# A change to a kernel

A Trainium2 kernel in raw Bass. Each change is traced through the code before it is run; then its result is given, and at the end why.

## The inputs

From the reference program:

~~~python
D_MODEL = 1024
BATCH = 1
SEQ = 1024
DEPTH = 2
N_MEM = 256
EPS = 1e-6
MLA_HEADS = 8
MLA_NOPE = 64
MLA_ROPE = 32
MLA_V = 64
MLA_Q_RANK = 256
MLA_KV_RANK = 128
ROPE_THETA = 10000.0
Q_BLOCK = 128
SSM_HEADS = 4
SSM_HEADDIM = 64
SSM_INNER = SSM_HEADS * SSM_HEADDIM
SSM_GROUPS = 2
SSM_STATE = 64
SSM_CONV = 4
SSM_CHUNK = 128
SSM_XBC = SSM_INNER + 2 * SSM_GROUPS * SSM_STATE
LRU_WIDTH = 256
LRU_BLOCKS = 4
LRU_BLOCK = LRU_WIDTH // LRU_BLOCKS
LRU_CONV = 4
LRU_C = 8.0
MEM_HEADS = 4
MEM_HEAD_DIM = D_MODEL // MEM_HEADS
D_FF = 4 * D_MODEL
MLA_OUT = MLA_HEADS * MLA_V
MIX_WIDTH = MLA_OUT + SSM_INNER + LRU_WIDTH
IN_SPLITS = (
    MLA_Q_RANK,
    MLA_KV_RANK,
    MLA_ROPE,
    SSM_INNER,
    SSM_INNER,
    SSM_GROUPS * SSM_STATE,
    SSM_GROUPS * SSM_STATE,
    SSM_HEADS,
    LRU_WIDTH,
    LRU_WIDTH,
)
D_IN_PROJ = sum(IN_SPLITS)
kernel_name = "hymba_mla_ssd_rglru_trunk"
~~~

The reference program's inputs, by name, type and shape:

~~~text
x: float32 [1, 1024, 1024]
mem: float32 [1, 256, 1024]
positions: int32 [1, 1024]
mix_norm_g: float32 [2, 1024]
w_in: float32 [2, 1024, 1700]
mla_q_norm_g: float32 [2, 256]
mla_kv_norm_g: float32 [2, 128]
mla_w_uq: float32 [2, 256, 768]
mla_w_ukv: float32 [2, 128, 1024]
mla_out_g: float32 [2, 512]
ssm_conv_w: float32 [2, 4, 512]
ssm_conv_b: float32 [2, 512]
ssm_dt_bias: float32 [2, 4]
ssm_a_log: float32 [2, 4]
ssm_d: float32 [2, 4]
ssm_norm_g: float32 [2, 256]
lru_conv_w: float32 [2, 4, 256]
lru_conv_b: float32 [2, 256]
lru_w_a: float32 [2, 4, 64, 64]
lru_b_a: float32 [2, 4, 64]
lru_w_i: float32 [2, 4, 64, 64]
lru_b_i: float32 [2, 4, 64]
lru_lambda: float32 [2, 256]
lru_out_g: float32 [2, 256]
w_out: float32 [2, 1024, 1024]
xattn_norm_g: float32 [2, 1024]
mem_norm_g: float32 [2, 1024]
w_mq: float32 [2, 1024, 1024]
w_mk: float32 [2, 1024, 1024]
w_mv: float32 [2, 1024, 1024]
w_mo: float32 [2, 1024, 1024]
mlp_norm_g: float32 [2, 1024]
w_mlp1: float32 [2, 1024, 4096]
w_mlp2: float32 [2, 4096, 1024]
final_norm_g: float32 [1024]
~~~

## The kernel

This version passes the check below. Parts that the changes do not touch are left out, as marked.

~~~python
from contextlib import ExitStack
import numpy as np
import concourse.bass as bass
from concourse import mybir
F32 = mybir.dt.float32
F32R = mybir.dt.float32r
I32 = mybir.dt.int32
ALU = mybir.AluOpType
ACT = mybir.ActivationFunctionType
AX = mybir.AxisListType
P = 128
DEPTH = 2
T = 1024
HT = 512
NBLK = T // P
D = 1024
DC = D // P
NMEM = 256
EPS = 1e-6
HEADS, NOPE, ROPE, DV = 8, 64, 32, 64
DQ = NOPE + ROPE
QR, KVR = 256, 128
SH, SP_, SN, SG = 4, 64, 64, 2
SI = SH * SP_
LW = 256
# ... lines 26 to 55 left out
TWO_PI = (6.28125, 0.0019350051879882812, 3.019916e-07)
class Chain:
    def __init__(self, eng, sem):
        self.eng, self.sem, self.n = eng, sem, 0
# ... lines 60 to 66 left out
def trunk(nc, xT, memT, posb, ropec, small, final_g, wt, wv, wh, lruw, outT):
    ctx = ExitStack()
    base = 16512
    K = 1024
    def at(name, offset, shape, dt=F32):
        return nc.alloc_sbuf_tensor_at(name, shape, dt, offset=base + offset, align_bytes=4)
    def sem(name):
        return ctx.enter_context(nc.semaphore(name))
    with ctx:
        A, B, RAW = 32 * K, 96 * K, 160 * K
# ... lines 77 to 79 left out
        CST = G2 + 8256
        x = at("x", 0, [P, DC, T])
        hA = at("hA", A, [P, 2, DC, T], F32R)
        hB = at("hB", B, [P, 2, DC, T], F32R)
        hm = at("hm", A, [P, 2, FFB // P, T], F32R)
        qT = [at("qT0", A, [P, T]), at("qT1", B + 24 * K, [P, T])]
        kT = [at("kT0", A + 4 * K, [P, T]), at("kT1", B + 28 * K, [P, T])]
        q_tmp = at("q_tmp", A + 8 * K, [P, T])
        chunk = at("chunk", A + 12 * K, [P, 4, P])
        v_tok = at("v_tok", A + 16 * K, [P, NBLK, HEADS * DV])
        y_mla = at("y_mla", A + 32 * K, [P, NBLK, HEADS * DV])
        prob = at("prob", A + 48 * K, [P, 2, T])
# ... lines 92 to 96 left out
        gt_s = at("gt_s", B + 32 * K, [P, 2, T])
# ... lines 98 to 111 left out
        sq = at("sq", G1 + 8 * K, [P, T])
# ... lines 113 to 122 left out
        cos_s = at("cos_s", G2, [P, T])
        sin_s = at("sin_s", G2 + 4 * K, [P, T])
        mem_s = at("mem_s", G2, [P, DC, NMEM])
        xprob = at("xprob", G2, [P, 2, XH, NMEM])
        ident = at("ident", CST, [P, P])
# ... lines 128 to 130 left out
        state = at("state", CST + 2048, [P, 2, SP_])
        sm = at("sm", CST + 2560, [P, NSM])
        o = CST + 2560 + 4 * NSM
        dtt = at("dtt", o, [P, NBLK, SH])
        att = at("att", o + 128, [P, NBLK, SH])
# ... lines 136 to 139 left out
        mx = at("mx", o + 340, [P, 2, 4])
        nmx = at("nmx", o + 372, [P, 2, 4])
        rsum = at("rsum", o + 404, [P, 2, 4])
        rinv = at("rinv", o + 436, [P, 2, 4])
        aneg = at("aneg", o + 468, [P, SH])
        spt = at("spt", o + 484, [P, 2, 2])
        epsc = at("epsc", o + 500, [P, 1])
# ... lines 147 to 178 stand in the diff
                pool.memset(epsc[:, :], EPS)
                for m in (tri_le, tri_gt, future):
                    pool.memset(m[:, :], 1.0)
                pool.memset(ident[:, :], 0.0).then_inc(cst, 1)
                pool.wait_ge(cst, 1)
                pool.affine_select(out=ident[:, :], in_=ident[:, :], compare_op=ALU.not_equal, fill=1.0,
# ... lines 185 to 187 left out
                pool.affine_select(out=tri_gt[:, :], in_=tri_gt[:, :], compare_op=ALU.is_gt, fill=0.0,
                                   base=0, pattern=[[-1, P]], channel_multiplier=1)
                pool.affine_select(out=future[:, :], in_=future[:, :], compare_op=ALU.is_gt, fill=0.0,
                                   base=0, pattern=[[1, P]], channel_multiplier=-1).then_inc(cst, 1)
# ... lines 192 to 233 stand in the diff
                pe.wait_ge(p_sum, 1)
                for b in range(2):
                    last = pe.matmul(ps[:, 0, b:b + 1], msq[:, 0, b * P:(b + 1) * P], ones[:, 0:1], start=True, stop=True)
                last.then_inc(p_mm, 1)
                pe.wait_ge(p_sum, 2)
                for b in range(2):
                    last = pe.matmul(ps[:, 1, b * P:(b + 1) * P], rcol[:, b:b + 1].to_broadcast([P, P]), ident[:, :],
                                     start=True, stop=True)
                last.then_inc(p_mm, 1)
        first = sem("layer_first")
        ld_small, ld_wv, ld_wh, ld_lru, ld_rope, ld_mem = (
            sem(n) for n in ("ld_small", "ld_wv", "ld_wh", "ld_lru", "ld_rope", "ld_mem"))
        raw_ready = [sem(f"raw_ready{i}") for i in range(2)]
        raw_free = [sem(f"raw_free{i}") for i in range(2)]
        w_ready = [sem(f"w_ready{i}") for i in range(2)]
        t_ready = [sem(f"t_ready{i}") for i in range(2)]
        t_free = [sem(f"t_free{i}") for i in range(2)]
        chv, cha = sem("chain_v"), sem("chain_a")
        h_hi, h_lo = sem("h_hi"), sem("h_lo")
        sum_ready, col_ready, root_ready, rcol_ready, bc_ready, bc_done = (
            sem(n) for n in ("sum_ready", "col_ready", "root_ready", "rcol_ready", "bc_ready", "bc_done"))
        sq_ready, sq_used = sem("sq_ready"), sem("sq_used")
        sp_a, sp_v = sem("softplus_a"), sem("softplus_v")
        act_done = sem("act_done")
        conv_done = sem("conv_done")
        gate_ps, gate_done, lru_a, lru_v, lru_xr = (sem(n) for n in ("gate_ps", "gate_done", "lru_a", "lru_v", "lru_xr"))
        dt_ps, prep = sem("dt_ps"), sem("prep")
        v_ps, v_done = sem("v_ps"), sem("v_done")
        q_ps, k_ps, q_act, q_dve, k_act = (sem(n) for n in ("q_ps", "k_ps", "q_act", "q_dve", "k_act"))
        s_ps, s_max, s_exp, pt_ps, pt_sb, o_ps, o_done = (
            sem(n) for n in ("s_ps", "s_max", "s_exp", "pt_ps", "pt_sb", "o_ps", "o_done"))
# ... lines 265 to 271 stand in the diff
            sem(n) for n in ("xs_ps", "xs_max", "xs_exp", "xp_n", "xpt_ps", "xpt_sb", "xo_ps", "xo_hi", "xo_lo"))
        hm_t, hm_sq, hm_hi, hm_lo, hm_used = (sem(n) for n in ("hm_t", "hm_sq", "hm_hi", "hm_lo", "hm_used"))
        last_sem = sem("layer_last")
        SCALE = 1.0 / float(np.sqrt(DQ))
        XSCALE = 1.0 / float(np.sqrt(XD))
        N_MIX, N_CQ, N_CKV, N_LRU, N_SSM0, N_SSM1, N_XA, N_MLP = range(8)
        def g(name, i=0, n=1):
            return sm[:, SM[name] + i:SM[name] + i + n]
        def stat(t, i):
            return t[:, (i // 4) % 2, i % 4:i % 4 + 1]
        with nc.Fori(0, DEPTH) as layer:
            with nc.Block() as block:
                @block.sync
                def _(sp):
                    sp.dma_start(sm[:, :], small[layer, :, :]).then_inc(ld_small, 16)
                    def load_pair(i, tile):
                        for s in range(2):
                            sp.wait_ge(raw_free[s], i + 1)
                            sp.dma_start(raw[:, s, :], wt[layer, tile + s, :, :]).then_inc(raw_ready[s], 16)
                    load_pair(0, 0)
                    sp.dma_start(lw_s[:, :, :, :], lruw[layer, :, :, :, :]).then_inc(ld_lru, 16)
                    sp.dma_start(wv_s[:, :], wv[layer, :, :]).then_inc(ld_wv, 16)
                    with sp.Fori(1, R_OUT) as i:
# ... lines 295 to 302 stand in the diff
                        sp.wait_ge(k_ps, h * 2)
                        sp.dma_start(wh_s[:, :], wh[layer, h, :, :]).then_inc(ld_wh, 16)
                    sp.wait_ge(k_ps, 2 * HEADS)
                    sp.dma_start(wh_s[:, :], wh[layer, HEADS - 1, :, :]).then_inc(ld_wh, 16)
                    sp.wait_ge(q_dve, 3 * (HEADS + 1))
                    sp.dma_start(mem_s[:, :, :], memn_d).then_inc(ld_mem, 16)
# ... lines 309 to 311 left out
                def _(pool):
                    for s in range(2):
                        pool.sem_inc(raw_free[s], 1)
                    def split(r, s, used, n):
# ... lines 316 to 323 left out
                        pool.sem_inc(raw_free[s], 1)
# ... lines 325 to 358 left out
                def _(pe):
# ... lines 360 to 374 left out
                    def pair(r, u, rhs, cols=T, hooks=None):
                        for s in range(2):
                            pe.wait_ge(w_ready[s], r * 2 + 2)
                            pe.wait_ge(t_free[s], u + 1)
                            tile3(s, s, rhs, cols=cols, hooks=hooks if s == 0 else None).then_inc(t_ready[s], 1)
                    def of(h):
                        return lambda part, k, c, n: h[:, part, k, c:c + n]
                    def stats(i, src):
                        pe.wait_ge(sum_ready, i + 1)
                        if i:
                            pe.wait_ge(bc_done, i)
                        for b in range(NBLK):
                            last = pe.matmul(ps[:, 7, b:b + 1], src[:, b * P:(b + 1) * P], ones[:, 0:1], start=True, stop=True)
                        last.then_inc(col_ready, 1)
                        pe.wait_ge(rcol_ready, i + 1)
                        for b in range(NBLK):
                            last = pe.matmul(ps[:, 4 + b // 4, (b % 4) * P:(b % 4 + 1) * P],
                                             rcol[:, b:b + 1].to_broadcast([P, P]), ident[:, :], start=True, stop=True)
                        last.then_inc(bc_ready, 1)
                    def lru_gates(ch):
                        pe.wait_ge(lru_xr, ch + 1)
                        if ch == 0:
                            pe.wait_ge(bc_done, N_CKV + 1)
# ... lines 398 to 409 left out
                    stats(N_MIX, ss)
                    with pe.Fori(1, 3) as i:
                        pair(i, i, of(hA))
                    stats(N_CQ, sq)
                    stats(N_CKV, lr[:, 1, :])
                    pair(3, 3, of(hA))
# ... lines 416 to 429 stand in the diff
                    for b in range(NBLK):
                        if b >= 4:
                            pe.wait_ge(v_done, b - 3)
# ... lines 433 to 439 stand in the diff
                        for k in range(2):
                            last = pe.matmul(ps[:, 7, :], wq[:, k, :], cq_s[:, k, half * HT:(half + 1) * HT],
                                             start=(k == 0), stop=(k == 1))
                        last.then_inc(q_ps, 1)
                    def q_read(head, n):
                        pe.wait_ge(q_act, head * 2 + n)
                        pe.wait_ge(q_dve, head * 3 + n)
# ... lines 447 to 449 left out
                    def side(i, h):
# ... lines 451 to 473 left out
                        elif i == 6:
                            pe.wait_ge(m_exp, h * 2 + 2)
                            pe.wait_ge(m_ck, h + 1)
                            pe.matmul(ps[:, 7, 0:P], chunk[0:SN, 2, :], chunk[0:SN, 3, :],
                                      start=True, stop=True).then_inc(m_row, 1)
# ... lines 479 to 488 stand in the diff
                                rows = slice(gr * SN, (gr + 1) * SN)
                                for hh in range(2):
                                    dst = ps[hh * SP_:(hh + 1) * SP_, 7, gr * P:(gr + 1) * P]
                                    pe.matmul(dst, xd[:, 2 * gr + hh, :], sw[:, gr, hh, :], start=True, stop=False)
                                    pe.matmul(dst, state[rows, hh, :], ce[rows, hh, :], start=False, stop=True)
                                    last = pe.matmul(ps[rows, 7, 2 * P + hh * SP_:2 * P + (hh + 1) * SP_], bd[:, gr, hh, :],
                                                     xd[:, 2 * gr + hh, :], start=True, stop=True)
                                if gr == 0:
# ... lines 497 to 502 stand in the diff
                            w = min(4, i + 1 - j) * P
                            last = pe.matmul(ps[:, 2 * (m % 2) + j // 4, 0:w], qT[par][0:DQ, i * P:(i + 1) * P],
                                             kT[par][0:DQ, j * P:j * P + w], start=True, stop=True)
# ... lines 506 to 513 left out
                    def output(m, n, h):
                        pe.wait_ge(pt_sb, n + 1)
                        pe.wait_ge(o_done, n)
# ... lines 517 to 530 left out
                    pe.wait_ge(q_dve, 3)
                    scores(0)
                    with pe.Fori(0, HEADS // 2) as hp:
                        for m in range(2 * NBLK):
                            i, h, n = m % NBLK, hp * 2 + m // NBLK, hp * 16 + m
                            if i == NBLK - 1:
# ... lines 537 to 548 stand in the diff
                    pe.wait_ge(m_fin, HEADS)
                    stats(N_SSM0, sq)
                    stats(N_SSM1, ss)
                    pe.wait_ge(mix_v, NBLK)
# ... lines 553 to 634 left out
                    with pe.Fori(0, NFB) as b:
# ... lines 636 to 647 left out
                        pe.sem_inc(hm_used, 1)
                @block.scalar
                def _(act):
                    link = Chain(act, cha)
                    def softplus_a(i, v, e, l):
                        act.wait_ge(sp_v, 2 * i + 1)
                        link(act.activation(e, v, ACT.Abs))
                        link(act.activation(e, e, ACT.Exp, scale=-1.0))
                        act.activation(l, e, ACT.Ln, bias=ones[:, 0:1]).then_inc(sp_a, 1)
                    def root_of(i, width):
                        act.wait_ge(col_ready, i + 1)
                        act.activation(root[:, :], ps[:, 7, 0:8], ACT.Sqrt, bias=epsc[:, 0:1], scale=1.0 / width)\
                            .then_inc(root_ready, 1)
                    def keep_rstd(i):
                        act.wait_ge(bc_ready, i + 1)
# ... lines 663 to 668 stand in the diff
                            act.wait_ge(sq_used, k)
                        act.activation(sq[:, :], x[:, k, :], ACT.Square).then_inc(sq_ready, 1)
                    link(act.activation(aneg[:, :], g("a_log", 0, SH), ACT.Exp))
                    softplus_a(0, spt[:, 0, :], spt[:, 1, :], c8[:, 0, :])
                    root_of(N_MIX, D)
# ... lines 674 to 679 stand in the diff
                    def lru_act(ch):
                        for gate in range(2):
                            act.wait_ge(gate_ps, 2 * ch + gate + 1)
                            if gate == 0 and ch:
                                act.wait_ge(lru_v, 2 * ch)
                            act.activation(lr[:, gate, :], banks(4 + 2 * gate), ACT.Sigmoid,
                                           bias=g(("b_a", "b_i")[gate], ch)).then_inc(gate_done, 1)
                        act.wait_ge(gate_done, 2 * ch + 2)
                        link(act.activation(lr[:, 2, :], lr[:, 0, :], ACT.Exp, scale=c8[:, 1, ch:ch + 1]))
                        act.activation(lr[:, 0, :], lr[:, 0, :], ACT.Tanh, scale=c8[:, 0, ch:ch + 1]).then_inc(lru_a, 1)
                        act.wait_ge(lru_v, 2 * ch + 1)
                        act.activation(lr[:, 3, :], lr[:, 3, :], ACT.Sqrt, scale=2.0).then_inc(lru_a, 1)
                    lru_act(0)
                    for ch in range(2):
                        act.wait_ge(t_free[ch], 4 + 2)
# ... lines 695 to 704 stand in the diff
                    def keep_q(par, head, half):
                        act.wait_ge(q_ps, head * 2 + half + 1)
                        act.activation(qT[par][0:NOPE, half * HT:(half + 1) * HT], ps[0:NOPE, 7, :],
                                       ACT.Copy).then_inc(q_act, 1)
                    def keep_k(par, head, half):
# ... lines 710 to 712 left out
                    def probs(m, n):
# ... lines 714 to 717 left out
                        act.activation(prob[:, m % 2, 0:w], banks(2 * (m % 2))[:, 0:w], ACT.Exp,
                                       bias=stat(nmx, m), scale=SCALE, accum_out=stat(rsum, m)).then_inc(s_exp, 1)
# ... lines 720 to 724 left out
                    with act.Fori(0, HEADS // 2) as hp:
                        for m in range(2 * NBLK):
                            i, par = m % NBLK, m // NBLK
# ... lines 728 to 737 left out
                            if i == 3:
                                act.wait_ge(m_tr, h)
                                act.activation(chunk[:, :, :], xbc[:, :, bass.ds(h * P, P)], ACT.Copy).then_inc(m_ck, 1)
                            act.wait_ge(pt_ps, n + 1)
                            if m:
                                act.wait_ge(o_ps, n - 1)
                            act.activation(probT[:, m % 2, 0:(i + 1) * P], banks(4)[:, 0:(i + 1) * P],
# ... lines 745 to 751 stand in the diff
                        src = (z_s[:, 0, :], z_s[:, 1, :], gt_s[:, 0, :], gt_s[:, 1, :])[j]
                        if j == 0:
                            act.wait_ge(bc_done, N_SSM1 + 1)
                        act.activation(hB[:, 0, 4 + j, :], src, ACT.Copy).then_inc(mix_hi, 1)
# ... lines 756 to 762 left out
                    def residual_act(i, u, hdst, gain, done):
                        for s in range(2):
# ... lines 765 to 770 left out
                            act.activation(sq[:, :], x[:, m, :],
                                           ACT.Square).then_inc(sq_ready, 1)
# ... lines 773 to 778 left out
                    for half in range(2):
# ... lines 780 to 785 left out
                        act.activation(xv[:, :, half * HT:(half + 1) * HT], ps[:, 6:8, :], ACT.Copy).then_inc(mv_done, 1)
                    def xexp(i):
                        act.wait_ge(xs_max, i + 1)
                        for hd in range(XH):
                            ins = act.activation(xprob[:, i % 2, hd, :],
                                                 ps[:, 2 * (i % 2) + hd // 2, (hd % 2) * NMEM:(hd % 2 + 1) * NMEM],
                                                 ACT.Exp, bias=nmx[:, i % 2, hd:hd + 1], scale=XSCALE,
                                                 accum_out=rsum[:, i % 2, hd:hd + 1])
                        ins.then_inc(xs_exp, 1)
# ... lines 795 to 823 left out
                def _(dve):
# ... lines 825 to 828 left out
                    def softplus_v(i, out, v, e, l):
                        dve.wait_ge(sp_a, i + 1)
                        n = out.shape[-1]
                        u, w = (sq[:, 128:128 + n], sq[:, 192:192 + n])
                        link(dve.tensor_scalar(u, e, 1.0, None, ALU.add))
                        link(dve.tensor_scalar(w, u, -1.0, None, ALU.add))
                        link(dve.tensor_tensor(w, e, w, ALU.subtract))
                        link(dve.reciprocal(u, u))
                        link(dve.tensor_tensor(w, w, u, ALU.mult))
                        link(dve.tensor_tensor(w, w, l, ALU.add))
                        link(dve.scalar_tensor_tensor(out, v, 0.0, w, ALU.max, ALU.add))
                        return out
                    def rcol_of(i):
                        dve.wait_ge(root_ready, i + 1)
                        dve.reciprocal(rcol[:, :], root[:, :]).then_inc(rcol_ready, 1)
                    dve.wait_ge(ld_small, 16)
                    for k in range(DC):
                        dve.wait_ge(h_hi, k + 1)
                        dve.scalar_tensor_tensor(hA[:, 1, k, :], x[:, k, :], g("mix_g", k),
                                                 hA[:, 0, k, :].bitcast(F32), ALU.mult, ALU.subtract).then_inc(h_lo, 1)
                    link(dve.memset(ss[:, :], 0.0))
                    for k in range(DC):
                        dve.wait_ge(sq_ready, k + 1)
                        dve.tensor_tensor(ss[:, :], ss[:, :], sq[:, :], ALU.add).then_inc(sq_used, 1)
                        dve.wait_ge(sq_used, k + 1)
                    dve.sem_inc(sum_ready, 1)
                    link(dve.tensor_scalar(spt[:, 0, :], g("lam", 0, 2), -1.0, None, ALU.mult))
                    dve.sem_inc(sp_v, 1)
# ... lines 857 to 859 left out
                    dve.sem_inc(sp_v, 1)
# ... lines 861 to 863 left out
                    dve.wait_ge(bc_done, N_MIX + 1)
                    def take(t, out):
                        s, u = t % 2, t // 2
                        dve.wait_ge(t_ready[s], u + 1)
                        dve.tensor_tensor(out, banks(2 * s), rs[:, :], ALU.mult).then_inc(t_free[s], 1)
                        dve.wait_ge(t_free[s], u + 2)
                    def conv(t, out, w, b):
                        take(t, stage[:, 3:3 + T])
                        link(dve.tensor_scalar(out, stage[:, 3:3 + T], w[3], b, ALU.mult, ALU.add))
                        for k in (2, 1, 0):
                            ins = dve.scalar_tensor_tensor(out, stage[:, k:k + T], w[k], out, ALU.mult, ALU.add)
                            if k:
# ... lines 876 to 881 stand in the diff
                    link(dve.tensor_tensor(lr[:, 0, :], cq_s[:, 1, :], cq_s[:, 1, :], ALU.mult))
                    link(dve.tensor_tensor(sq[:, :], sq[:, :], lr[:, 0, :], ALU.add))
                    dve.sem_inc(sum_ready, 1)
                    take(T_CKV, ckv_s[:, :])
                    link(dve.tensor_tensor(lr[:, 1, :], ckv_s[:, :], ckv_s[:, :], ALU.mult))
                    dve.sem_inc(sum_ready, 1)
                    take(T_MISC, ss[:, :])
                    for ch in range(2):
                        conv(T_XR + ch, xr_s[:, ch, :], [g("lru_cw", 4 * ch + k) for k in range(4)], g("lru_cb", ch))
                        dve.sem_inc(lru_xr, 1)
                    rcol_of(N_CQ)
                    dve.wait_ge(bc_ready, N_CQ + 1)
                    for k in range(2):
                        last = dve.scalar_tensor_tensor(cq_s[:, k, :], cq_s[:, k, :], g("q_g", k), banks(4), ALU.mult, ALU.mult)
                    last.then_inc(bc_done, 1)
                    rcol_of(N_CKV)
                    dve.wait_ge(bc_ready, N_CKV + 1)
                    dve.scalar_tensor_tensor(ckv_s[:, :], ckv_s[:, :], g("kv_g"), banks(4), ALU.mult, ALU.mult)\
                        .then_inc(bc_done, 1)
                    for ch in range(2):
                        take(T_GT + ch, gt_s[:, ch, :])
                    def lru_dve(ch):
                        r_, i_, a_, d_ = (lr[:, j, :] for j in range(4))
                        dve.wait_ge(lru_a, 2 * ch + 1)
# ... lines 906 to 908 left out
                        dve.sem_inc(lru_v, 1)
                        link(dve.tensor_tensor(i_, i_, xr_s[:, ch, :], ALU.mult))
                        dve.wait_ge(lru_a, 2 * ch + 2)
                        link(dve.tensor_tensor(i_, i_, d_, ALU.mult))
                        link(dve.tensor_tensor_scan(d_, a_, i_, 0.0, ALU.mult, ALU.add))
                        dve.wait_ge(act_done, ch + 1)
                        link(dve.tensor_tensor(gt_s[:, ch, :], gt_s[:, ch, :], d_, ALU.mult))
                        dve.sem_inc(lru_v, 1)
                    lru_dve(0)
                    for ch in range(2):
                        take(T_Z + ch, z_s[:, ch, :])
                    lru_dve(1)
                    link(dve.tensor_tensor(sq[:, :], gt_s[:, 0, :], gt_s[:, 0, :], ALU.mult))
                    link(dve.tensor_tensor(lr[:, 3, :], gt_s[:, 1, :], gt_s[:, 1, :], ALU.mult))
                    link(dve.tensor_tensor(sq[:, :], sq[:, :], lr[:, 3, :], ALU.add))
                    dve.sem_inc(sum_ready, 1)
# ... lines 925 to 952 stand in the diff
                        cols = slice(half * HT, (half + 1) * HT)
                        dve.wait_ge(q_ps, head * 2 + half + 1)
# ... lines 955 to 963 stand in the diff
                        src = banks(2 * (m % 2))
                        link(dve.scalar_tensor_tensor(src[:, i * P:(i + 1) * P], future[:, :], NEG,
                                                      src[:, i * P:(i + 1) * P], ALU.mult, ALU.add))
                        link(dve.tensor_reduce(stat(mx, m), src[:, 0:(i + 1) * P], AX.X, ALU.max))
                        dve.tensor_scalar(stat(nmx, m), stat(mx, m), -SCALE, None, ALU.mult).then_inc(s_max, 1)
                    def head_out(m, n, h):
                        dve.wait_ge(o_ps, n + 1)
                        link(dve.reciprocal(stat(rinv, m), stat(rsum, m)))
                        dve.tensor_scalar(y_mla[:, m % NBLK, bass.ds(h * DV, DV)], ps[:, 6, 0:DV],
                                          stat(rinv, m), None, ALU.mult).then_inc(o_done, 1)
                    def ssm_step(i, h):
                        if i == 3:
# ... lines 976 to 978 left out
                            dve.sem_inc(m_aU, 1)
                        elif i == 5:
                            dve.wait_ge(m_exp, h * 2 + 2)
                            for gr in range(SG):
                                rows = slice(gr * SN, (gr + 1) * SN)
                                ins = dve.tensor_tensor(ce[rows, :, :],
# ... lines 985 to 987 left out
                        elif i == 6:
                            dve.wait_ge(m_cb, h + 1)
                            dve.tensor_tensor(cbm[:, :, :], ps[:, 7, 0:2 * P].rearrange("p (g t) -> p g t", g=SG),
                                              tri_le[:, :].unsqueeze(1).to_broadcast([P, SG, P]), ALU.mult).then_inc(m_op, 1)
                            dve.wait_ge(m_op, h * 3 + 1)
                            dve.tensor_tensor(sw[:, :, :, :], cbm[:, :, :].unsqueeze(2).to_broadcast([P, SG, 2, P]),
                                              EL[:, :, :].rearrange("p (g a) t -> p g a t", g=SG), ALU.mult).then_inc(m_op, 1)
                            dve.wait_ge(m_tr, h + 1)
# ... lines 996 to 998 left out
                            dve.tensor_tensor(bd[:, :, :, :],
# ... lines 1000 to 1002 left out
                                              .to_broadcast([P, SG, 2, SN]), ALU.mult).then_inc(m_op, 1)
                        elif i == 7:
# ... lines 1005 to 1012 left out
                            for gr in range(SG):
                                ins = dve.scalar_tensor_tensor(xs_s[:, gr, bass.ds(h * P, P)], xs_s[:, gr, bass.ds(h * P, P)],
                                                               g("d_skip", gr), ps[:, 7, gr * P:(gr + 1) * P],
                                                               ALU.mult, ALU.add)
                            link(ins)
                            dve.tensor_tensor(z_s[:, :, bass.ds(h * P, P)], z_s[:, :, bass.ds(h * P, P)],
# ... lines 1019 to 1024 stand in the diff
                        for m in range(2 * NBLK):
                            i, par = m % NBLK, m // NBLK
                            h, n = hp * 2 + par, hp * 16 + m
                            row_max(m + 1, n + 1)
                            if m:
# ... lines 1030 to 1035 stand in the diff
                    dve.wait_ge(m_fin, HEADS)
                    link.restart()
                    dve.tensor_tensor(sq[:, :], z_s[:, 0, :], z_s[:, 0, :], ALU.mult).then_inc(sum_ready, 1)
                    dve.tensor_tensor(ss[:, :], z_s[:, 1, :], z_s[:, 1, :], ALU.mult).then_inc(sum_ready, 1)
                    for i, n in ((0, N_SSM0), (1, N_SSM1)):
                        rcol_of(n)
# ... lines 1042 to 1051 stand in the diff
                        dve.tensor_scalar(y_mla[:, b, :], y_mla[:, b, :], rcol[:, b:b + 1], None, ALU.mult).then_inc(mix_v, 1)
                    for j in range(4):
                        src = (z_s[:, 0, :], z_s[:, 1, :], gt_s[:, 0, :], gt_s[:, 1, :])[j]
# ... lines 1055 to 1063 left out
                    def residual(i, u, hdst, gain, done):
                        for s in range(2):
# ... lines 1066 to 1068 left out
                            dve.tensor_tensor(xm, banks(2 * s), xm, ALU.add).then_inc(t_free[s], 1)
# ... lines 1070 to 1075 left out
                            dve.tensor_tensor(ss[:, :], ss[:, :], sq[:, :], ALU.add).then_inc(sq_used, 1)
                            dve.wait_ge(sq_used, m + done + 1)
                    link(dve.memset(ss[:, :], 0.0))
                    for i in range(DC // 2):
                        residual(i, U_OUT, hA, "xattn_g", DC)
                        if i == 0:
                            dve.wait_ge(ld_mem, 16)
                            for k in range(DC):
                                ins = dve.tensor_scalar(mem_s[:, k, :], mem_s[:, k, :], g("mem_g", k), None, ALU.mult)
                            link(ins)
                            dve.sem_inc(mg_v, 1)
                    dve.sem_inc(sum_ready, 1)
# ... lines 1088 to 1091 left out
                    dve.wait_ge(bc_done, N_XA + 1)
# ... lines 1093 to 1150 left out
        with nc.Block() as block:
# ... lines 1152 to 1179 left out
            def _(dve):
                for k in range(DC):
                    dve.wait_ge(f_a, k + 1)
                    if k == 0:
                        dve.tensor_copy(ss[:, :], sq[:, :]).then_inc(f_v, 1)
                    else:
                        dve.tensor_tensor(ss[:, :], ss[:, :], sq[:, :], ALU.add).then_inc(f_v, 1)
# ... lines 1187 to 1191 left out
                dve.sem_inc(f_v, 1)
# ... lines 1193 to 1201 left out
def kernel(**inputs):
# ... lines 1203 to 1206 left out
    i = {k: _np.asarray(v) for k, v in inputs.items()}
    L = DEPTH
    xT = i["x"][0].T.reshape(DC, P, T).transpose(1, 0, 2)
# ... lines 1210 to 1219 stand in the diff
    w_in = _np.concatenate([w[:, :, C_CQ:C_CQ + QR], w[:, :, C_CKV:C_CKV + KVR], misc,
                            w[:, :, C_XR:C_XR + LW], w[:, :, C_GT:C_GT + LW], w[:, :, C_Z:C_Z + SI],
                            w[:, :, C_XS:C_XS + SI + 2 * SG * SN]], axis=2)
    w1 = _tiles(i["w_mlp1"]).reshape(L, NFB, 4, P, TILE)
    w2 = _tiles(i["w_mlp2"], rows=FFB, cols=2 * P).reshape(L, NFB, 4, P, TILE)
    mlp = _np.concatenate([w1, w2], axis=2).reshape(L, -1, P, TILE)
# ... lines 1226 to 1271 left out
~~~

## The check

Each version is built for the chip and then run in the instruction-level simulator with its race detector on. The run must end, and the outputs must be finite and agree with the reference within bounds. A version can fail by a data race, a semaphore race, a deadlock, NaN or inf, wrong values, a read of memory that it has not written, or a refusal by the build. The simulator fills memory that was never written with NaN and refuses most reads of bytes that still belong to an earlier tile.

## Change 1, to the kernel above

~~~diff
--- before.py
+++ after.py
@@ -147,32 +147,32 @@
         ps = ctx.enter_context(nc.psum_tensor("ps", [P, 8, HT], F32))
         def banks(b, n=2):
             return ps[:, b:b + n, :].rearrange("p b t -> p (b t)")
-        rope_d = nc.dram_tensor("rope_tables", [2, P, T], F32, kind="Internal").ap()
+        rope_d = nc.dram_tensor("rope_tables", [P, T], F32, kind="Internal").ap()
         memn_d = nc.dram_tensor("memory_normed", [P, DC, NMEM], F32, kind="Internal").ap()
-        ld0, cst, pv, pa, pm, pst, p_sum, p_mm = (
-            sem(n) for n in ("ld0", "constants", "pre_chain", "pre_act", "pre_dve", "pre_store", "pre_sum", "pre_mm"))
+        ld_m, ld_p, ld_x, cst, pv, pa, pm, pst, p_sum, p_mm = (
+            sem(n) for n in ("ld_memory", "ld_positions", "ld_x", "constants", "pre_chain", "pre_act", "pre_dve",
+                             "pre_store", "pre_sum", "pre_mm"))
         with nc.Block() as block:
             pos_i = at("pos_i", A, [P, T], I32)
             posf = at("posf", A + 4 * K, [P, T])
             ang = at("ang", A + 8 * K, [P, T])
             turn = at("turn", A + 12 * K, [P, T])
             red = at("red", A + 16 * K, [P, T])
-            tab = at("tab", A + 20 * K, [P, 2, T])
-            rc = at("rc", A + 28 * K, [P, 2])
+            rc = at("rc", A + 28 * K, [P, 3])
             msq = at("msq", A + 32 * K, [P, DC, NMEM])
-            memp = at("memp", A + 40 * K, [P, DC, NMEM])
+            memp = at("memp", B, [P, DC, NMEM])
+            tab = at("tab", B + 20 * K, [P, T])
             @block.sync
             def _(sp):
-                sp.dma_start(pos_i[:, :], posb).then_inc(ld0, 16)
-                sp.dma_start(rc[:, :], ropec).then_inc(ld0, 16)
-                sp.dma_start(memp[:, :, :], memT).then_inc(ld0, 16)
-                sp.dma_start(x[:, :, :], xT).then_inc(ld0, 16)
+                sp.dma_start(memp[:, :, :], memT).then_inc(ld_m, 16)
+                sp.dma_start(rc[:, :], ropec).then_inc(ld_p, 16)
+                sp.dma_start(pos_i[:, :], posb).then_inc(ld_p, 16)
+                for k in range(DC):
+                    sp.dma_start(x[:, k, :], xT[:, k, :]).then_inc(ld_x, 16)
                 sp.wait_ge(pa, 2)
-                sp.dma_start(rope_d.rearrange("a p t -> p a t"), tab[:, :, :]).then_inc(pst, 16)
-                sp.wait_ge(pm, 3)
+                sp.dma_start(rope_d, tab[:, :]).then_inc(pst, 16)
+                sp.wait_ge(pm, 2)
                 sp.dma_start(memn_d, memp[:, :, :]).then_inc(pst, 16)
-                sp.wait_ge(pst, 32)
-                sp.wait_ge(ld0, 64)
             @block.gpsimd
             def _(pool):
                 pool.memset(ones[:, :], 1.0)
@@ -192,42 +192,36 @@
             @block.vector
             def _(dve):
                 link = Chain(dve, pv)
-                dve.wait_ge(ld0, 64)
+                dve.wait_ge(ld_m, 16)
+                link(dve.tensor_tensor(msq[:, :, :], memp[:, :, :], memp[:, :, :], ALU.mult))
+                for w in (4, 2, 1):
+                    link(dve.tensor_tensor(msq[:, 0:w, :], msq[:, 0:w, :], msq[:, w:2 * w, :], ALU.add))
+                dve.sem_inc(p_sum, 1)
+                dve.wait_ge(ld_p, 32)
                 link(dve.tensor_copy(posf[:, :], pos_i[:, :]))
                 link(dve.tensor_scalar(ang[:, :], posf[:, :], rc[:, 0:1], None, ALU.mult))
-                for half, quarter in ((0, 0.25), (1, 0.0)):
-                    link(dve.tensor_scalar(turn[:, :], ang[:, :], float(1 / (2 * np.pi)), quarter, ALU.mult, ALU.add))
-                    link(dve.tensor_scalar(turn[:, :], turn[:, :], 12582912.0, None, ALU.add))
-                    link(dve.tensor_scalar(turn[:, :], turn[:, :], -12582912.0, None, ALU.add))
-                    if half:
-                        dve.wait_ge(pa, 1)
-                    link(dve.scalar_tensor_tensor(red[:, :], turn[:, :], -TWO_PI[0], ang[:, :], ALU.mult, ALU.add))
-                    link(dve.scalar_tensor_tensor(red[:, :], turn[:, :], -TWO_PI[1], red[:, :], ALU.mult, ALU.add))
-                    link(dve.scalar_tensor_tensor(red[:, :], turn[:, :], -TWO_PI[2], red[:, :], ALU.mult, ALU.add))
-                    if not half:
-                        link(dve.tensor_scalar(red[:, :], red[:, :], float(np.pi / 2), None, ALU.add))
-                    link(dve.tensor_scalar(red[:, :], red[:, :], 3.1415925, -3.1415925, ALU.min, ALU.max))
-                    dve.sem_inc(pm, 1)
-                link(dve.tensor_tensor(msq[:, :, :], memp[:, :, :], memp[:, :, :], ALU.mult))
-                for c in range(1, DC):
-                    link(dve.tensor_tensor(msq[:, 0, :], msq[:, 0, :], msq[:, c, :], ALU.add))
-                dve.sem_inc(p_sum, 1)
-                dve.wait_ge(pa, 3)
+                dve.wait_ge(pa, 1)
                 link(dve.reciprocal(rcol[:, 0:2], root[:, 0:2]))
                 dve.sem_inc(p_sum, 1)
+                link(dve.tensor_scalar(turn[:, :], ang[:, :], float(1 / (2 * np.pi)), rc[:, 1:2], ALU.mult, ALU.add))
+                link(dve.tensor_scalar(turn[:, :], turn[:, :], 12582912.0, None, ALU.add))
+                link(dve.tensor_scalar(turn[:, :], turn[:, :], -12582912.0, None, ALU.add))
+                link(dve.scalar_tensor_tensor(red[:, :], turn[:, :], -TWO_PI[0], ang[:, :], ALU.mult, ALU.add))
+                link(dve.scalar_tensor_tensor(red[:, :], turn[:, :], -TWO_PI[1], red[:, :], ALU.mult, ALU.add))
+                link(dve.scalar_tensor_tensor(red[:, :], turn[:, :], -TWO_PI[2], red[:, :], ALU.mult, ALU.add))
+                link(dve.tensor_scalar(red[:, :], red[:, :], rc[:, 2:3], None, ALU.add))
+                link(dve.tensor_scalar(red[:, :], red[:, :], 3.1415925, -3.1415925, ALU.min, ALU.max))
+                dve.sem_inc(pm, 1)
                 dve.wait_ge(p_mm, 2)
-                for c in range(DC):
-                    last = dve.tensor_tensor(memp[:, c, :], memp[:, c, :], ps[:, 1, 0:NMEM], ALU.mult)
-                last.then_inc(pm, 1)
+                dve.tensor_tensor(memp[:, :, :], memp[:, :, :],
+                                  ps[:, 1, 0:NMEM].unsqueeze(1).to_broadcast([P, DC, NMEM]), ALU.mult).then_inc(pm, 1)
             @block.scalar
             def _(act):
-                for half in range(2):
-                    act.wait_ge(pm, half + 1)
-                    act.activation(tab[:, half, :], red[:, :], ACT.Sin).then_inc(pa, 1)
-                    act.wait_ge(pa, half + 1)
                 act.wait_ge(cst, 2)
                 act.wait_ge(p_mm, 1)
                 act.activation(root[:, 0:2], ps[:, 0, 0:2], ACT.Sqrt, bias=epsc[:, 0:1], scale=1.0 / D).then_inc(pa, 1)
+                act.wait_ge(pm, 1)
+                act.activation(tab[:, :], red[:, :], ACT.Sin).then_inc(pa, 1)
             @block.tensor
             def _(pe):
                 pe.wait_ge(cst, 2)
@@ -265,7 +259,6 @@
         m_ck, m_aU, m_dec, m_exp, m_row, m_cb, m_tr, m_op, m_y, m_fin = (
             sem(n) for n in ("m_ck", "m_aU", "m_dec", "m_exp", "m_row", "m_cb", "m_tr", "m_op", "m_y", "m_fin"))
         mix_a, mix_v, mix_ps, mix_hi, mix_lo = (sem(n) for n in ("mix_a", "mix_v", "mix_ps", "mix_hi", "mix_lo"))
-        mix_sum = sem("mix_sum")
         mg_v, mg_hi, mg_lo = sem("mg_v"), sem("mg_hi"), sem("mg_lo")
         mv_ps, mv_done = sem("mv_ps"), sem("mv_done")
         xs_ps, xs_max, xs_exp, xp_n, xpt_ps, xpt_sb, xo_ps, xo_hi, xo_lo = (
@@ -295,8 +288,9 @@
                         load_pair(i, 2 * i)
                     sp.wait_ge(conv_done, 6)
                     sp.wait_ge(gate_done, 4)
-                    sp.dma_start(cos_s[:, :], rope_d[0, :, :]).then_inc(ld_rope, 16)
-                    sp.dma_start(sin_s[:, :], rope_d[1, :, :]).then_inc(ld_rope, 16)
+                    sp.wait_ge(pst, 32)
+                    sp.dma_start(cos_s[NOPE:P, :], rope_d[0:NOPE, :]).then_inc(ld_rope, 16)
+                    sp.dma_start(sin_s[NOPE:P, :], rope_d[NOPE:P, :]).then_inc(ld_rope, 16)
                     load_pair(R_OUT, 2 * R_OUT)
                     sp.dma_start(wh_s[:, :], wh[layer, 0, :, :]).then_inc(ld_wh, 16)
                     with sp.Fori(1, HEADS) as h:
@@ -416,14 +410,14 @@
                     lru_gates(0)
                     pair(4, 4, of(hA))
                     lru_gates(1)
-                    with pe.Fori(5, 7) as i:
-                        pair(i, i, of(hA))
+                    pair(5, 5, of(hA))
                     pe.wait_ge(gate_done, 4)
-                    stats(N_LRU, sq)
-                    pe.wait_ge(prep, 1)
                     for b in range(NBLK):
                         last = pe.transpose(ps[:, 6, b * 32:(b + 1) * 32], ss[0:32, b * P:(b + 1) * P], ident[0:32, 0:32])
                     last.then_inc(dt_ps, 1)
+                    stats(N_LRU, sq)
+                    pair(6, 6, of(hA))
+                    pe.wait_ge(prep, 1)
                     pe.wait_ge(ld_wv, 16)
                     pe.wait_ge(t_free[0], U_OUT + 1)
                     pe.wait_ge(t_free[1], U_OUT + 1)
@@ -433,7 +427,7 @@
                         pe.matmul(ps[:, b % 4, :], ckv_s[:, b * P:(b + 1) * P], wv_s[:, :],
                                   start=True, stop=True).then_inc(v_ps, 1)
                     pe.wait_ge(v_done, NBLK)
-                    pe.wait_ge(prep, 3)
+                    pe.wait_ge(prep, 2)
                     wq = wh_s[:, 0:2 * P].rearrange("p (k c) -> p k c", k=2)
                     wk = wh_s[:, 2 * P:WH]
                     def project_q(half):
@@ -479,10 +473,6 @@
                             pe.wait_ge(m_row, h * 2 + 1)
                             pe.matmul(ps[:, 7, P:2 * P], chunk[SN:2 * SN, 2, :], chunk[SN:2 * SN, 3, :],
                                       start=True, stop=True).then_inc(m_cb, 1)
-                            pe.wait_ge(m_op, h * 3 + 1)
-                            for c in range(3):
-                                last = pe.transpose(ps[:, 7, c * P:(c + 1) * P], chunk[:, c, :], ident[:, :])
-                            last.then_inc(m_tr, 1)
                         else:
                             pe.wait_ge(m_op, h * 3 + 3)
                             for gr in range(SG):
@@ -497,6 +487,11 @@
                                     last.then_inc(m_row, 1)
                                     pe.wait_ge(m_row, h * 2 + 2)
                             last.then_inc(m_y, 1)
+                    def ssm_by_token(h):
+                        pe.wait_ge(m_op, h * 3 + 1)
+                        for c in range(3):
+                            last = pe.transpose(ps[:, 7, c * P:(c + 1) * P], chunk[:, c, :], ident[:, :])
+                        last.then_inc(m_tr, 1)
                     def scores(m):
                         i, par = m % NBLK, (m // NBLK) % 2
                         for j in range(0, i + 1, 4):
@@ -537,12 +532,15 @@
                                 pe.wait_ge(q_dve, h * 3 + 6)
                             pe.wait_ge(s_exp, n)
                             scores(m + 1)
+                            if i == NBLK - 1:
+                                side(i, h)
                             if m:
                                 output(m - 1, n - 1, hp * 2 + (m - 1) // NBLK)
-                            if m < 2 * NBLK - 1:
+                            if i < NBLK - 1:
                                 side(i, h)
                             probs_T(m, n)
-                        side(NBLK - 1, h)
+                            if i == NBLK - 2:
+                                ssm_by_token(h)
                         output(m, n, h)
                     pe.wait_ge(o_done, HEADS * NBLK)
                     pe.wait_ge(s_exp, HEADS * NBLK + 1)
@@ -663,6 +661,7 @@
                         act.activation(rs[:, :], banks(4), ACT.Copy).then_inc(bc_done, 1)
                     act.wait_ge(ld_small, 16)
                     for k in range(DC):
+                        act.wait_ge(ld_x, 16 * k + 16)
                         act.activation(hA[:, 0, k, :], x[:, k, :], ACT.Copy, scale=g("mix_g", k)).then_inc(h_hi, 1)
                     for k in range(DC):
                         if k >= 1:
@@ -674,6 +673,7 @@
                     keep_rstd(N_MIX)
                     root_of(N_CQ, QR)
                     root_of(N_CKV, KVR)
+                    act.wait_ge(pst, 32)
                     for ch in range(2):
                         act.wait_ge(t_free[ch], 3 + 2)
                         act.activation(gt_s[:, ch, :], gt_s[:, ch, :], ACT.Gelu_apprx_tanh).then_inc(act_done, 1)
@@ -695,10 +695,11 @@
                         act.activation(z_s[:, ch, :], z_s[:, ch, :], ACT.Silu).then_inc(act_done, 1)
                     lru_act(1)
                     for j, dst in enumerate((xs_s[:, 0, :], xs_s[:, 1, :], b_s[:, :], c_s[:, :])):
+                        if j == 1:
+                            root_of(N_LRU, LW)
+                            softplus_a(1, sq[:, 0:32], sq[:, 32:64], sq[:, 64:96])
                         act.wait_ge(conv_done, 3 + j)
                         act.activation(dst, dst, ACT.Silu).then_inc(act_done, 1)
-                    root_of(N_LRU, LW)
-                    softplus_a(1, sq[:, 0:32], sq[:, 32:64], sq[:, 64:96])
                     for b in range(NBLK):
                         act.wait_ge(v_ps, b + 1)
                         act.activation(v_tok[:, b, :], ps[:, b % 4, :], ACT.Copy).then_inc(v_done, 1)
@@ -745,7 +746,10 @@
                                            ACT.Copy).then_inc(pt_sb, 1)
                     root_of(N_SSM0, SI // SG)
                     root_of(N_SSM1, SI // SG)
-                    act.wait_ge(mix_sum, 1)
+                    act.wait_ge(o_done, HEADS * NBLK)
+                    for b in range(NBLK):
+                        ins = act.activation(prob[:, 0, 0:HT], y_mla[:, b, :], ACT.Square, accum_out=stat(mx, b))
+                        link(ins)
                     act.activation(root[:, :], mx[:, :, :].rearrange("p a b -> p (a b)"), ACT.Sqrt,
                                    bias=epsc[:, 0:1], scale=1.0 / (HEADS * DV)).then_inc(mix_a, 1)
                     for j in range(4):
@@ -876,6 +880,7 @@
                                 link(ins)
                         link(ins)
                         dve.sem_inc(conv_done, 1)
+                    dve.wait_ge(pst, 32)
                     take(T_CQ, cq_s[:, 0, :])
                     take(T_CQ + 1, cq_s[:, 1, :])
                     link(dve.tensor_tensor(sq[:, :], cq_s[:, 0, :], cq_s[:, 0, :], ALU.mult))
@@ -925,28 +930,29 @@
                     for j, (t, dst) in enumerate(((T_XS, xs_s[:, 0, :]), (T_XS + 1, xs_s[:, 1, :]),
                                                   (T_B, b_s[:, :]), (T_C, c_s[:, :]))):
                         conv(t, dst, [g("ssm_cw", 4 * j + k) for k in range(4)], g("ssm_cb", j))
-                    rcol_of(N_LRU)
-                    dve.wait_ge(bc_ready, N_LRU + 1)
-                    for ch in range(2):
-                        last = dve.scalar_tensor_tensor(gt_s[:, ch, :], gt_s[:, ch, :], g("lru_g", ch), banks(4), ALU.mult, ALU.mult)
-                    last.then_inc(bc_done, 1)
-                    dve.sem_inc(prep, 1)
+                        if j == 0:
+                            rcol_of(N_LRU)
+                            dve.wait_ge(bc_ready, N_LRU + 1)
+                            for ch in range(2):
+                                last = dve.scalar_tensor_tensor(gt_s[:, ch, :], gt_s[:, ch, :], g("lru_g", ch), banks(4), ALU.mult, ALU.mult)
+                            last.then_inc(bc_done, 1)
+                            dve.sem_inc(prep, 1)
+                            dve.wait_ge(dt_ps, 1)
+                            v, e, l = (sq[:, 32 * j:32 * j + 32] for j in range(3))
+                            v3 = v.rearrange("p (b h) -> p b h", h=SH)
+                            link(dve.tensor_tensor(v3, ps[:, 6, 0:256].rearrange("p (b c) -> p b c", c=32)[:, :, 0:SH],
+                                                   g("dt_b", 0, SH).unsqueeze(1).to_broadcast([P, NBLK, SH]), ALU.add))
+                            dve.sem_inc(sp_v, 1)
+                        elif j == 1:
+                            softplus_v(1, dtt[:, :, :].rearrange("p b h -> p (b h)"), v, e, l)
+                            link(dve.tensor_tensor(att[:, :, :], dtt[:, :, :],
+                                                   aneg[:, :].unsqueeze(1).to_broadcast([P, NBLK, SH]), ALU.mult))
+                            link(dve.memset(state[:, :, :], 0.0))
                     dve.wait_ge(ld_rope, 32)
                     dve.tensor_tensor(kT[0][NOPE:DQ, :], ss[NOPE:DQ, :], cos_s[NOPE:DQ, :], ALU.mult)
                     link(dve.tensor_tensor(q_tmp[NOPE:DQ, :], ss[DQ:P, :], sin_s[DQ:P, :], ALU.mult))
                     for par in range(2):
                         link(dve.tensor_tensor(kT[1 - par][NOPE:DQ, :], kT[0][NOPE:DQ, :], q_tmp[NOPE:DQ, :], ALU.add))
-                    dve.sem_inc(prep, 1)
-                    dve.wait_ge(dt_ps, 1)
-                    v, e, l = (sq[:, 32 * j:32 * j + 32] for j in range(3))
-                    v3 = v.rearrange("p (b h) -> p b h", h=SH)
-                    link(dve.tensor_tensor(v3, ps[:, 6, 0:256].rearrange("p (b c) -> p b c", c=32)[:, :, 0:SH],
-                                           g("dt_b", 0, SH).unsqueeze(1).to_broadcast([P, NBLK, SH]), ALU.add))
-                    dve.sem_inc(sp_v, 1)
-                    softplus_v(1, dtt[:, :, :].rearrange("p b h -> p (b h)"), v, e, l)
-                    link(dve.tensor_tensor(att[:, :, :], dtt[:, :, :],
-                                           aneg[:, :].unsqueeze(1).to_broadcast([P, NBLK, SH]), ALU.mult))
-                    link(dve.memset(state[:, :, :], 0.0))
                     dve.sem_inc(prep, 1)
                     dve.wait_ge(act_done, 8)
                     def rotate_q(par, head, half):
@@ -955,9 +961,9 @@
                         dve.tensor_tensor(qT[par][NOPE:DQ, cols], ps[NOPE:DQ, 7, :], cos_s[NOPE:DQ, cols], ALU.mult)
                         link(dve.tensor_tensor(q_tmp[NOPE:DQ, cols], ps[DQ:P, 7, :], sin_s[DQ:P, cols], ALU.mult))
                         dve.sem_inc(q_dve, 1)
-                        if half:
-                            dve.tensor_tensor(qT[par][NOPE:DQ, :], qT[par][NOPE:DQ, :], q_tmp[NOPE:DQ, :],
-                                              ALU.add).then_inc(q_dve, 1)
+                    def rotate_add(par):
+                        dve.tensor_tensor(qT[par][NOPE:DQ, :], qT[par][NOPE:DQ, :], q_tmp[NOPE:DQ, :],
+                                          ALU.add).then_inc(q_dve, 1)
                     def row_max(m, n):
                         dve.wait_ge(s_ps, n + 1)
                         i = m % NBLK
@@ -1019,6 +1025,7 @@
                                               xs_s[:, :, bass.ds(h * P, P)], ALU.mult).then_inc(m_fin, 1)
                     for half in range(2):
                         rotate_q(0, 0, half)
+                    rotate_add(0)
                     row_max(0, 0)
                     with dve.Fori(0, HEADS // 2) as hp:
                         link.restart()
@@ -1030,6 +1037,8 @@
                                 head_out(m - 1, n - 1, hp * 2 + (m - 1) // NBLK)
                             if i < 2:
                                 rotate_q(1 - par, h + 1, i)
+                            elif i == 4:
+                                rotate_add(1 - par)
                             ssm_step(i, h)
                         head_out(m, n, h)
                     dve.wait_ge(o_done, HEADS * NBLK)
@@ -1042,10 +1051,6 @@
                         dve.wait_ge(bc_ready, n + 1)
                         dve.scalar_tensor_tensor(z_s[:, i, :], z_s[:, i, :], g("ssm_g", i), banks(4), ALU.mult, ALU.mult)\
                             .then_inc(bc_done, 1)
-                    for b in range(NBLK):
-                        link(dve.tensor_tensor(q_tmp[:, 0:HT], y_mla[:, b, :], y_mla[:, b, :], ALU.mult))
-                        link(dve.tensor_reduce(mx[:, b // 4, b % 4:b % 4 + 1], q_tmp[:, 0:HT], AX.X, ALU.add))
-                    dve.sem_inc(mix_sum, 1)
                     dve.wait_ge(mix_a, 1)
                     link(dve.reciprocal(rcol[:, :], root[:, :]))
                     for b in range(NBLK):
@@ -1210,10 +1215,10 @@
     memT = i["mem"][0].T.reshape(DC, P, NMEM).transpose(1, 0, 2)
     posb = _np.broadcast_to(i["positions"].reshape(1, T), (P, T))
     inv = (10000.0 ** (-_np.arange(ROPE // 2) * 2.0 / ROPE)).astype(_np.float32)
-    ropec = _np.zeros((P, 2), _np.float32)
-    for r in (NOPE, DQ):
-        for half in range(2):
-            ropec[r + 16 * half:r + 16 * half + 16, 0] = inv if half else -inv
+    ropec = _np.zeros((P, 3), _np.float32)
+    ropec[:, 0] = _np.tile(_np.concatenate([-inv, inv]), P // ROPE)
+    ropec[0:NOPE, 1] = 0.25
+    ropec[0:NOPE, 2] = _np.float32(_np.pi / 2)
     w = i["w_in"]
     swapped = _np.concatenate([w[:, :, C_KR + 16:C_KR + 32], w[:, :, C_KR:C_KR + 16]], axis=2)
     misc = _np.concatenate([w[:, :, C_DT:C_DT + 64], w[:, :, C_KR:C_KR + 32], swapped], axis=2)
~~~

### Trace

1. Hunks in order.
- Preamble: `rope_d` becomes `[P, T]`. `ld0` splits into `ld_m`, `ld_p`, `ld_x`. `memp` moves to B and `tab` to B+20K. `x` arrives in eight DMAs on `ld_x`. The end waits on `pst` and the loads go.
- Preamble vector/scalar: memory sums come first as a tree, then one sine pass with `rc[:, 1:2]` and `rc[:, 2:3]`. `pm` ends at 2, `pa` at 2.
- `mix_sum` is removed.
- Layer sync: `pst` wait, then half-tables into `cos_s`/`sin_s` partitions 64..127.
- PE: pairs 5 and 6 are separated, dt transposes (bank 6) move ahead of `stats(N_LRU)`, and `prep` ends at 2.
- PE: `ssm_by_token` is split out of side 6, and side 7 moves before `output`.
- Scalar: `ld_x` waits per chunk, a `pst` wait, `root_of(N_LRU)` and softplus at j == 1, squares of `y_mla` into `prob` with sums in `mx`.
- Vector: `pst` wait, LRU norm and dt inside the conv loop, `rotate_add` at i == 4, mix sums removed.
- Host: `ropec` is `[P, 3]`.

2. Rope values. Rows 0..63 carry quarter 0.25 and offset pi/2, rows 64..127 carry 0 and 0. The frequency column repeats -inv(16), inv(16) four times, so rows 64..127 match the old ones and rows 0..63 are their copies. `cos_s[NOPE:P] <- rope_d[0:NOPE]` gets cosines and `sin_s[NOPE:P] <- rope_d[NOPE:P]` gets signed sines. Readers use `NOPE:DQ` and `DQ:P` only, all inside 64..127. An immediate beside a `[P, 1]` scalar is an ordinary form. The values hold.

3. Memory sums. w = 4 adds chunks 4..7 to 0..3, w = 2 adds 2..3 to 0..1, w = 1 adds 1 to 0, each linked. PE reads `msq[:, 0, ...]` after `p_sum` 1. The sqrt gives `pa` 1, the reciprocal gives `p_sum` 2, PE gives `p_mm` 2. Vector reaches `pm` 1 before needing `p_mm` 2, and scalar needs `pm` 1 only after the sqrt. No cycle. The broadcast multiply has a single PSUM input.

4. Do the stores still read B when the layer writes it? `memp` is B..B+8K and `tab` B+20K..24K. Layer 0 first writes `hA` in A (A..B), `sq`, `ss`, `rs`. Vector waits `pst` 32 before `take(T_CQ, ...)`, and scalar before Gelu. Sync waits 32 before reading `rope_d`, and `memn_d` is read later on that same issuer. Addresses of `lw_s`, `wv_s` and the split weights are left out, so overlap there cannot be judged. The two `pst` increments are awaited only as a total.

5. The `x` loads. Sync runs `for k in range(DC): sp.dma_start(x[:, k, :], xT[:, k, :]).then_inc(ld_x, 16)` with no wait between, so eight DMAs are in flight on one semaphore, total 128. Scalar runs `act.wait_ge(ld_x, 16 * k + 16)` and then reads `x[:, k, :]`. What can raise `ld_x` to 16 at k = 0? Each DMA has 128 partitions on its slowest dimension, so 16 engines each post +1. The Trainium skill's DMA page says engines finish independently and that with two DMAs sharing a semaphore such a wait can pass before DMA k has landed, because DMA k+1's early completions fill the count. Here engine 0 could finish chunks 0 and 1 (2), others likewise, reaching 16 while engine 15 has not landed chunk 0.

6. Middle trip, k = 3: threshold 64, which can include increments from chunks 4..7. Last trip, k = 7: threshold 128 is the full total and safe. Does anything earlier order chunk 0? The preamble formerly held `sp.wait_ge(ld0, 64)` at its end and vector waited the total; both are removed. `ld_small` 16 concerns `sm` on another semaphore; whether it also completes the `x` DMAs, issued earlier on the same queue, is not settled here. The intervening `pa` and `pm` waits on sync concern compute only. So seven of eight waits on `ld_x`, taken by themselves, can be met by different increments; whether the read of `x` rests on them turns on `ld_small`. Vector reads `x` behind `h_hi`. In layer 1 `ld_x` is already 128, so only layer 0 is in question.

7. `ld_p` also has two DMAs in flight, but its only wait is 32, the sum. `ld_m` has one. `ld_rope` waits 32, the sum. `raw_ready[s]` is reissued only after `raw_free[s]`. So `ld_x` is the one new partial count.

8. LRU/dt reorder. PE: pair 5 (tiles 10, 11), `gate_done` 4, transposes of `ss` into bank 6 (`ss` precedes `lru_xr`), then `stats(N_LRU, sq)` waiting `rcol_ready`. Vector reaches `rcol_of` after tile 10's conv gives `conv_done` 3. Scalar's j = 0 waits 3, then `root_of`. `bc_ready` follows, then `sp_v` 3, which softplus 1 awaits, before `conv_done` 4 is needed. PE goes on to pair 6. No cycle. `sq` is overwritten only after `bc_ready`, hence after PE read it.

9. `kT` aliases `hA`. Vector writes it after taking tile 13, the last user of `hA`. `prep`: 1 in j == 0, 2 after `kT`; PE waits 1 and 2. Counts agree.

10. Attention loop. At i == 6 PE does side 6 (`m_cb`), `probs_T`, then `ssm_by_token` waiting `m_op` h*3+1, which vector raises after reading bank 7 cols 0..255. Vector then waits `m_tr` h+1. At i == 7 side 7 waits `m_op` h*3+3, produced in vector's trip 6, whose earlier part needs only outputs already issued. `rotate_add` at i == 4 brings `q_dve` to (h+1)*3+3 = h*3+6, as PE waits at i == 7. At h = 0, `rotate_add(0)` gives 3. Nothing printed touches `q_tmp` between i = 1 and 4; part of step 3 is left out.

11. Mix norm. Scalar waits `o_done` 64, so `prob` and `y_mla` are settled. `stat(mx, b)` covers eight columns in b order, matching the rearrange. Vector scales `y_mla` after `mix_a` 1.

12. Weighing. Arithmetic, counts and loop orders hold. The fault is step 5: partial waits on `ld_x` with eight unordered DMAs incrementing it, met at the start of layer 0. The forecast is a semaphore race report, with the unordered `x` access as its companion. The remaining doubt is whether the detector treats one issuer's DMAs as completing in order.

Verdict before the run: it fails with a semaphore race (chance of passing: 36 in 100).

### Result

The version failed with a data race.

~~~text
RaceCondition: Single-core race (core 0)
WRITE(root_106) without proper synchronization with prior op READ(root_106) which is DVE instruction #612, but this WRITE is only synchronized with DVE instructions through #611.
Prior Instruction I-4935 : DVE Reciprocal wait:S[root_ready]>=6 out=[dt.float32@rcol_107_set:[[8, 128], [1, 8]]] in=[dt.float32@root_106_set:[[8, 128], [1, 8]]]  update:S[rcol_ready]++1
Current Instruction I-3918 : ACT Activation wait:S[chain_a]>=15 out=[dt.float32@root_106_set:[[8, 128], [1, 8]]] in=[dt.float32@mx_108_set:[[8, 128], [1, 8]], dt.float32@epsc_114_set:[[1, 128], [1, 1]], 0.001953125, 0] func=ActivationFunctionType.Sqrt  update:S[mix_a]++1
~~~

## Trying a fix

The message says that ACT's mix `Sqrt` (I-3918) overwrites `root` while DVE Reciprocal #612 may still read it. That reader waits `root_ready` 6, so it is `rcol_of(N_SSM1)`, with `N_SSM1` 5. Removing `act.wait_ge(mix_sum, 1)` set it off: vector raised `mix_sum` after that reciprocal. Its replacement, `o_done` 64, precedes it, and chain_a 15 orders only ACT. A repair can supply `rcol_ready` 6, raised by the reader itself, just before the `Sqrt`, so the squares stay free. Earlier `root_of` calls need `col_ready`, whose sums follow the previous reciprocal or `bc_done`. Separately, the message does not show the fault that step 5 forecast; taken alone, its partial waits on shared `ld_x` prove no chunk landed, and one semaphore per chunk keeps the split loads.

~~~diff
--- before.py
+++ after.py
@@ -150,7 +150,8 @@
         rope_d = nc.dram_tensor("rope_tables", [P, T], F32, kind="Internal").ap()
         memn_d = nc.dram_tensor("memory_normed", [P, DC, NMEM], F32, kind="Internal").ap()
-        ld_m, ld_p, ld_x, cst, pv, pa, pm, pst, p_sum, p_mm = (
-            sem(n) for n in ("ld_memory", "ld_positions", "ld_x", "constants", "pre_chain", "pre_act", "pre_dve",
+        ld_m, ld_p, cst, pv, pa, pm, pst, p_sum, p_mm = (
+            sem(n) for n in ("ld_memory", "ld_positions", "constants", "pre_chain", "pre_act", "pre_dve",
                              "pre_store", "pre_sum", "pre_mm"))
+        ld_x = [sem(f"ld_x{k}") for k in range(DC)]
         with nc.Block() as block:
             pos_i = at("pos_i", A, [P, T], I32)
@@ -169,5 +170,5 @@
                 sp.dma_start(pos_i[:, :], posb).then_inc(ld_p, 16)
                 for k in range(DC):
-                    sp.dma_start(x[:, k, :], xT[:, k, :]).then_inc(ld_x, 16)
+                    sp.dma_start(x[:, k, :], xT[:, k, :]).then_inc(ld_x[k], 16)
                 sp.wait_ge(pa, 2)
                 sp.dma_start(rope_d, tab[:, :]).then_inc(pst, 16)
@@ -662,5 +663,5 @@
                     act.wait_ge(ld_small, 16)
                     for k in range(DC):
-                        act.wait_ge(ld_x, 16 * k + 16)
+                        act.wait_ge(ld_x[k], 16)
                         act.activation(hA[:, 0, k, :], x[:, k, :], ACT.Copy, scale=g("mix_g", k)).then_inc(h_hi, 1)
                     for k in range(DC):
@@ -751,4 +752,5 @@
                         ins = act.activation(prob[:, 0, 0:HT], y_mla[:, b, :], ACT.Square, accum_out=stat(mx, b))
                         link(ins)
+                    act.wait_ge(rcol_ready, N_SSM1 + 1)
                     act.activation(root[:, :], mx[:, :, :].rearrange("p a b -> p (a b)"), ACT.Sqrt,
                                    bias=epsc[:, 0:1], scale=1.0 / (HEADS * DV)).then_inc(mix_a, 1)
~~~

The `Sqrt` now follows the sixth reciprocal. No cycle arises: ACT issues the sixth `root_ready` before this wait, and a seventh `rcol_ready` needs a later ACT root. Each `ld_x` wait now names one whole DMA, and its count stays at 16 in layer 1. The new risks are seven more semaphores and a fault in the residual stages or layer 1 that the first race hid. Both look small, so a pass is likely. Chance of passing: 82 in 100.

The patched version passed the check.

The run confirms that, with both hunks in, nothing is reported through both layers; the patched version was not run on a chip. The `rcol_ready` wait cures the race. The `ld_x` hunk was not tested alone, so the run does not show that the check needs it; it keeps the split loads and costs seven semaphores. Of the old waits on the shared `ld_x` only the first seven were partial: the last, for 128, was the full total and did prove that every chunk had landed. That `rcol_ready` starts again from zero in layer 1 while `ld_x` keeps its count rests on lines that are left out. Moving the `bc_done` wait of `j == 0` ahead of the `Sqrt` would also order it, after the `z_s` multiply too.

## Why change 1 failed

The rule, from the Trainium skill's overview, is that engines are independent and ordered only by semaphores. Before the change `mix_sum` stood between the two uses of `root`.

The missing order is real on a chip too: an early write would give `rcol` wrong rstd values for the SSM norm. DVE is normally already waiting at that reciprocal while ACT still runs eight squares, so harm would need a long DVE delay (not run).

The trace in hindsight. Step 11 went wrong. It said "Scalar waits `o_done` 64, so `prob` and `y_mla` are settled" and checked only the operands of the new squares, the columns of `mx` and the later scaling of `y_mla`. It never asked who last read `root`, the output of the `Sqrt` that follows. Step 1 listed "`mix_sum` is removed", but no step listed what that wait had protected. The printed `rcol_of`, `for i, n in ((0, N_SSM0), (1, N_SSM1))` and the deleted `dve.sem_inc(mix_sum, 1)` after that loop would have shown it. Step 12 therefore placed the reported fault wrongly with "The fault is step 5": the missing order is in the straight-line code after the attention loop, which its "loop orders hold" does not cover.

Steps 5 and 6 named a different fault. The failing run went past those waits in layer 0 and reported only the race on `root`, so it does not show that this checker objects to them. In the patched version each chunk of `x` raises its own `ld_x[k]`, and each wait is for the full 16.

To carry over. When a change moves work to another engine and deletes a handshake, list every buffer that the deleted wait ordered, including the last reader on the other engine of a small scratch tile such as `root` that is about to be rewritten.
